# A change to a kernel

A Trainium2 kernel in Tile. Each change is traced through the code before it is run; then its result is given, and at the end why.

## The inputs

From the reference program:

~~~python
D_MODEL = 1024
BATCH = 1
SEQ = 1024
DEPTH = 1
DEC_BATCH = 1
DEC_SEQ = 32
PAST_LEN = 512
CHUNK = 64
N_PREV_CHUNKS = 8
BAND_PAST = N_PREV_CHUNKS * CHUNK
BAND = BAND_PAST + CHUNK
HEAD_DIM = 64
D_MIX = D_MODEL
D_A = D_MIX // 2
D_B = D_MIX - D_A
N_HEADS_A = D_A // HEAD_DIM
N_HEADS_B = D_B // HEAD_DIM
REL_CLIP = 128
SB_BLOCK = 128
D_PLE = 256
RMS_EPS = 1e-6
D_IN = 4 * D_A + 4 * D_B
ATTN_SCALE = HEAD_DIM ** -0.5
NEG_INF = -1e30
SPLIT_IDX = [int(v) for v in np.cumsum([D_A] * 4 + [D_B] * 4)[:-1]]
kernel_name = "hybrid_band_stickbreaking_stream_step"
_drawn_inputs = setup_inputs
def setup_inputs(seed: int = 0) -> dict:
    key = jax.random.key(seed)
    ks = jax.random.split(key, 16)
    f32 = jnp.float32
    la = min(BAND_PAST, PAST_LEN)
    nrm = lambda k, shape: jax.random.normal(k, shape, f32)
    return {
        "x_prompt": nrm(ks[0], (BATCH, SEQ, D_MODEL)),
        "x_sample": nrm(ks[1], (DEC_BATCH, DEC_SEQ, D_MODEL)),
        "p_prompt": nrm(ks[2], (DEPTH, BATCH, SEQ, D_PLE)),
        "p_sample": nrm(ks[3], (DEPTH, DEC_BATCH, DEC_SEQ, D_PLE)),
        "cache_a_k": nrm(ks[4], (DEPTH, DEC_BATCH, la, N_HEADS_A, HEAD_DIM)),
        "cache_a_v": nrm(ks[5], (DEPTH, DEC_BATCH, la, N_HEADS_A, HEAD_DIM)),
        "cache_b_k": nrm(ks[6], (DEPTH, DEC_BATCH, PAST_LEN, N_HEADS_B, HEAD_DIM)),
        "cache_b_v": nrm(ks[7], (DEPTH, DEC_BATCH, PAST_LEN, N_HEADS_B, HEAD_DIM)),
        "g_pre": 1.0 + 0.05 * nrm(ks[8], (DEPTH, D_MODEL)),
        "w_in": nrm(ks[9], (DEPTH, D_MODEL, D_IN)) * D_MODEL ** -0.5,
        "rel_bias": 0.1 * nrm(ks[10], (DEPTH, N_HEADS_A, 2 * REL_CLIP + 1)),
        "w_out": nrm(ks[11], (DEPTH, D_MIX, D_MODEL)) * D_MIX ** -0.5,
        "g_post": 1.0 + 0.05 * nrm(ks[12], (DEPTH, D_MODEL)),
        "w_ple": nrm(ks[13], (DEPTH, D_PLE, D_MODEL)) * D_PLE ** -0.5,
        "w_ple_gate": nrm(ks[14], (DEPTH, D_MODEL, D_MODEL)) * D_MODEL ** -0.5,
    }
def setup_inputs(seed=0):
    import zlib
    import numpy as np
    out = dict(_drawn_inputs(seed))
    spreads = {}
    factors = {'rel_bias': 6.319}
    for name, (base, spread) in spreads.items():
        noise = np.random.default_rng([zlib.crc32(name.encode()), seed]).standard_normal(out[name].shape)
        drawn = base * np.exp(spread * noise) if base else spread * noise
        out[name] = __import__('jax').numpy.asarray(drawn.astype(out[name].dtype))
    for name, factor in factors.items():
        out[name] = (out[name] * factor).astype(out[name].dtype)
    return out
~~~

## The kernel

This version passes the check below.

~~~python
from contextlib import ExitStack
import concourse.bass as bass
import concourse.tile as tile
from concourse import mybir
from concourse.masks import make_identity
from concourse._compat import with_exitstack
F32 = mybir.dt.float32
F32R = mybir.dt.float32r
AF = mybir.ActivationFunctionType
ALU = mybir.AluOpType
P = 128
D = 1024
SEQ = 1024
NS = 32
T = SEQ + NS
CH = 352
NCH = 3
KD = 8
PAST = 512
HD = 64
NEG = -1e30
EPS = 1e-6
SCALE = HD ** -0.5
NT = 9
def f(ap):
    return ap.bitcast(F32)
@with_exitstack
def stream_step(
    ctx: ExitStack, tc: tile.TileContext,
    x_prompt, x_sample, p_prompt, p_sample,
    cache_a_k, cache_a_v, cache_b_k, cache_b_v,
    g_pre, w_in, rel_bias, w_out, g_post, w_ple, w_gate,
    y_p, y_s, ak_p, av_p, bk_p, bv_p, ak_s, av_s, bk_s, bv_s,
):
    nc = tc.nc
    dma = nc.sync.dma_start
    const = ctx.enter_context(tc.tile_pool(name="const", bufs=1))
    dram = ctx.enter_context(tc.tile_pool(name="scratch", bufs=1, space=bass.MemoryType.DRAM))
    ps = ctx.enter_context(tc.tile_pool(name="ps", bufs=1, space=bass.MemoryType.PSUM))
    PS_BUFS = {"mm": 2, "S": 3, "T": 2, "PV": 1}
    def psum(tag, name):
        return ps.tile([P, 512], F32, tag=tag, name=name, bufs=PS_BUFS[tag])
    o_dr = [dram.tile([8, P, 2 * P], F32, tag=f"o_dr{g}", name=f"o_dr{g}") for g in range(4)]
    os_dr = dram.tile([8, P, NS], F32, tag="os_dr", name="os_dr")
    g_dr = dram.tile([8, P, T], F32, tag="g_dr", name="g_dr")
    r_dr = dram.tile([8, 768], F32, tag="r_dr", name="r_dr")
    ple_dr = dram.tile([T, D], F32, tag="ple_dr", name="ple_dr")
    small = ctx.enter_context(tc.tile_pool(name="small", bufs=1))
    wpool = ctx.enter_context(tc.tile_pool(name="wpool", bufs=1, side="right"))
    top = ExitStack()
    hnp = top.enter_context(tc.tile_pool(name="hnp", bufs=1, side="right"))
    hnh = [hnp.tile([P, KD, CH], F32R, tag=f"hnh{c}", name=f"hnh{c}") for c in range(NCH)]
    hnl = [hnp.tile([P, KD, CH], F32R, tag=f"hnl{c}", name=f"hnl{c}") for c in range(NCH)]
    at2 = top.enter_context(tc.tile_pool(name="at2", bufs=1, side="right"))
    at_stack = ExitStack()
    ident = const.tile([P, P], F32, tag="ident", name="ident")
    make_identity(nc, ident)
    halfp = const.tile([P, 1], F32, tag="halfp", name="halfp")
    nc.gpsimd.memset(halfp, -0.5)
    maskb = const.tile([P, P], F32, tag="maskb", name="maskb")
    nc.gpsimd.memset(maskb, 0.0)
    nc.gpsimd.affine_select(
        out=maskb, in_=maskb, pattern=[[-1, P]], base=0, channel_multiplier=1,
        compare_op=ALU.is_gt, fill=NEG,
    )
    masks = const.tile([P, NS], F32, tag="masks", name="masks")
    qsS = const.tile([P, 4, NS], F32, tag="qsS", name="qsS")
    ksS = const.tile([P, 4, NS], F32, tag="ksS", name="ksS")
    vsT = const.tile([NS, 4, P], F32, tag="vsT", name="vsT")
    at0 = ctx.enter_context(tc.tile_pool(name="at0", bufs=1))
    at = at_stack.enter_context(tc.tile_pool(name="at", bufs=1))
    opnd = [at0, at]
    def rstd_of(ms, name, n):
        r = small.tile([P, 1], F32, tag="rstd", name=name, bufs=4)
        nc.gpsimd.tensor_scalar(r[0:n], ms[0:n], EPS, None, ALU.add)
        nc.gpsimd.tensor_tensor(r[0:n], r[0:n], halfp[0:n], ALU.pow)
        return r
    NAMES = ["qA", "kA", "vA", "gA", "qB", "kB", "vB", "gB"]
    raws, loaded = {}, {}
    def load_w(j):
        if j >= len(order) or j in raws:
            return
        kind, p = order[j]
        c0 = NAMES.index(kind) * 512 + p * P
        raws[j] = []
        for kh in range(2):
            raw = wpool.tile([P, 4, P], F32, tag="wr", name=f"wr_{kind}{p}_{kh}", bufs=4)
            dma(raw, w_in[0, kh * 512:(kh + 1) * 512, c0:c0 + P].rearrange("(k p) c -> p k c", p=P))
            raws[j].append(raw)
    def ensure(j):
        if j >= len(order) or j in loaded:
            return
        load_w(j)
        kind, p = order[j]
        loaded[j] = []
        for kh in range(2):
            raw = raws[j][kh]
            hi = wpool.tile([P, 4, P], F32R, tag="wh", name=f"wh_{kind}{p}_{kh}", bufs=4)
            lo = wpool.tile([P, 4, P], F32R, tag="wl", name=f"wl_{kind}{p}_{kh}", bufs=4)
            nc.vector.tensor_copy(hi, raw)
            nc.gpsimd.tensor_tensor(lo, raw, f(hi), ALU.subtract)
            loaded[j].append((hi, lo))
    def load_x(t):
        n = min(P, T - t * P)
        xt = at.tile([P, D], F32, tag="om", name=f"x{t}", bufs=3)
        dma(xt[0:n], x_prompt[0, t * P:t * P + n, :] if t < 8 else x_sample[0])
        return xt, n
    HALF = [slice(0, 512), slice(512, 1024)]
    TURN = {(1, 0): "S", (1, 1): "S", (2, 0): "S", (2, 1): "PV"}
    def norm_tile(t, xt, n, gp):
        sq = at.tile([P, D], F32, tag="be", name=f"sq{t}", bufs=3)
        ms = small.tile([P, 1], F32, tag="ms", name=f"ms{t}", bufs=4)
        nc.scalar.activation(sq[0:n], xt[0:n], AF.Square, scale=1.0 / 32.0, accum_out=ms[0:n])
        r = rstd_of(ms, f"rs{t}", n)
        for kh in range(2):
            nc.vector.scalar_tensor_tensor(sq[0:n, HALF[kh]], xt[0:n, HALF[kh]], r[0:n], gp[0:n, HALF[kh]], ALU.mult, ALU.mult)
            pt = psum(TURN.get((t, kh), "T"), f"ptx{t}_{kh}")
            for k in range(4):
                nc.tensor.transpose(pt[:, k * P:k * P + n], sq[0:n, (kh * 4 + k) * P:(kh * 4 + k + 1) * P], ident[0:n, 0:n])
            src = pt.rearrange("p (k t) -> p k t", k=4)
            lo_t, end = t * P, t * P + n
            a = lo_t
            while a < end:
                c = a // CH
                b = min(end, (c + 1) * CH)
                dst = (slice(None), slice(kh * 4, kh * 4 + 4), slice(a - c * CH, b - c * CH))
                sv = src[:, :, a - lo_t:b - lo_t]
                nc.scalar.copy(hnh[c][dst], sv)
                nc.vector.tensor_tensor(hnl[c][dst], sv, f(hnh[c][dst]), ALU.subtract)
                a = b
    def bias_rows():
        rb = at.tile([8, 257], F32, tag="om", name="rb", bufs=3)
        dma(rb, rel_bias[0])
        R = at.tile([8, 768], F32, tag="be", name="R", bufs=3)
        nc.gpsimd.memset(R, 0.0)
        nc.vector.tensor_scalar(R[:, 256:768], R[:, 256:768], rb[:, 0:1], None, ALU.add)
        nc.vector.tensor_copy(R[:, 0:256], rb[:, 0:256][:, ::-1])
        dma(r_dr, R)
    def bias_src(h, rows, first, cols):
        base = r_dr[h:h + 1, 640 - first - cols:641 - first]
        return bass.AP(tensor=base.tensor, offset=base.offset, ap=[[1, rows], [1, cols]])
    KDh, KLD, Lq, V2 = {}, {}, {}, {}
    def halves(h):
        return slice(h * HD, (h + 1) * HD), slice((1 - h) * HD, (2 - h) * HD)
    def prep_k(nm, h, st):
        r, o = halves(h)
        kd = opnd[h].tile([P, SEQ], F32R, tag=f"kd{h}", name=f"kd{nm}{h}")
        kl = opnd[h].tile([P, SEQ], F32R, tag=f"kl{h}", name=f"kl{nm}{h}")
        nc.vector.tensor_copy(kd[r], st[r, 0:SEQ])
        nc.vector.tensor_tensor(kl[r], st[r, 0:SEQ], f(kd[r]), ALU.subtract)
        dma(f(kd[o]), f(kd[r]))
        dma(f(kl[o]), f(kl[r]))
        KDh[h], KLD[h] = kd, kl
    def prep_q(nm, h, st):
        r, o = halves(h)
        L = opnd[h].tile([P, SEQ], F32R, tag=f"L{h}", name=f"L{nm}{h}")
        nc.vector.tensor_copy(L[r], st[r, 0:SEQ])
        nc.vector.tensor_tensor(L[o], st[r, 0:SEQ], f(L[r]), ALU.subtract)
        Lq[h] = L
    def prep_v(nm, h, tok):
        r, o = halves(h)
        v2 = opnd[h].tile([P, 8, P], F32R, tag=f"v2{h}", name=f"v2{nm}{h}")
        nc.vector.tensor_copy(v2[:, :, r], tok[:, 0:8, r])
        nc.vector.tensor_tensor(v2[:, :, o], tok[:, 0:8, r], f(v2[:, :, r]), ALU.subtract)
        V2[h] = v2
    def sidx(ab, p):
        return (0 if ab == "A" else 4) + p
    def token_major(ab, p, src, nm, b0):
        out = at2.tile([P, NT, P], F32, tag="tok", name=f"{nm}t{ab}{p}", bufs=2)
        for g0 in range(b0, 8, 4):
            pt = psum("T", f"pt{nm}{ab}{p}_{g0}")
            for b in range(4):
                nc.tensor.transpose(pt[:, b * P:(b + 1) * P], src[:, (g0 + b) * P:(g0 + b + 1) * P], ident)
            nc.scalar.copy(out[:, g0:g0 + 4, :], pt.rearrange("p (b c) -> p b c", b=4))
        pt = psum("T", f"pt{nm}{ab}{p}_s")
        nc.tensor.transpose(pt[0:NS, 0:P], src[:, SEQ:T], ident)
        nc.scalar.copy(out[0:NS, 8, :], pt[0:NS, 0:P])
        return out
    def cache_out(ab, p, tok, o_p, o_s):
        b0 = 4 if ab == "A" else 0
        h2 = slice(2 * p, 2 * p + 2)
        dma(o_p[0, 0, :, h2, :].rearrange("(b p) h d -> p b (h d)", p=P), tok[:, b0:8, :])
        dma(o_s[0, 0, :, h2, :].rearrange("p h d -> p (h d)"), tok[0:NS, 8, :])
    src_of = {}
    def col_steps(j):
        kind, p = order[j]
        ab, k = kind[1], kind[0]
        n = sidx(ab, p)
        box = {}
        steps = []
        def mms(c, part):
            if part == 0:
                if c == 0:
                    ensure(j)
                    ensure(j + 1)
                    if k != "g":
                        box["st"] = at2.tile([P, T], F32, tag="stg", name=f"st{kind}{p}", bufs=3)
                box["acc"] = psum("mm", f"mm_{kind}{p}_{c}")[:, 0:CH]
            acc = box["acc"]
            hi, lo = loaded[j][part // 2]
            for kk in range(part % 2 * 2, part % 2 * 2 + 2):
                kg = part // 2 * 4 + kk
                for q, (a, b) in enumerate(((hi, hnh), (hi, hnl), (lo, hnh))):
                    nc.tensor.matmul(acc, a[:, kk, :], b[c][:, kg, :], start=(kg == 0 and q == 0), stop=(kg == KD - 1 and q == 2))
            if part < 3:
                return
            cs = slice(c * CH, (c + 1) * CH)
            if k == "g":
                sg = at2.tile([P, CH], F32, tag="sg", name=f"sg{kind}{p}_{c}", bufs=2)
                nc.scalar.activation(sg, acc, AF.Sigmoid)
                nc.vector.tensor_tensor(sg, acc, sg, ALU.mult)
                dma(g_dr[n, :, cs], sg)
            elif k == "q":
                nc.scalar.activation(box["st"][:, cs], acc, AF.Copy, scale=SCALE)
            else:
                nc.scalar.copy(box["st"][:, cs], acc)
        for c in range(NCH):
            for part in range(4):
                steps.append((0.9, lambda c=c, part=part: mms(c, part)))
        def after_q():
            src_of["q", ab, p] = box["st"]
            nc.gpsimd.tensor_scalar(qsS[:, n % 4, :], box["st"][:, SEQ:T], 1.0, 1.0, ALU.mult, ALU.mult)
        def after_k():
            src_of["k", ab, p] = box["st"]
            nc.gpsimd.tensor_scalar(ksS[:, n % 4, :], box["st"][:, SEQ:T], 1.0, 1.0, ALU.mult, ALU.mult)
        def out_k():
            tok = token_major(ab, p, box["st"], "k", 4 if ab == "A" else 0)
            cache_out(ab, p, tok, *((ak_p, ak_s) if ab == "A" else (bk_p, bk_s)))
        def after_v():
            tok = token_major(ab, p, box["st"], "v", 0)
            src_of["v", ab, p] = tok
            nc.gpsimd.tensor_scalar(vsT[:, n % 4, :], tok[0:NS, 8, :], 1.0, 1.0, ALU.mult, ALU.mult)
            cache_out(ab, p, tok, *((av_p, av_s) if ab == "A" else (bv_p, bv_s)))
        if k == "q":
            steps.append((0.0, after_q))
        elif k == "k":
            steps.append((0.0, after_k))
            steps.append((1.0, out_k))
        elif k == "v":
            steps.append((1.0, after_v))
        return steps
    def attention(ab, p, h):
        nm = f"{ab}{p}{h}"
        state = {}
        box = {}
        def begin():
            if ab == "A":
                bias = at2.tile([P, 640], F32, tag="bias", name=f"bias{nm}", bufs=2)
                dma(bias, bias_src(2 * p + h, P, 0, 640))
                nc.gpsimd.memset(bias[0:HD, 0:HD], NEG)
                nc.gpsimd.memset(bias[HD:P, 576:640], NEG)
                box["bias"] = bias
        def lo_block(i):
            return max(0, i - 4) if ab == "A" else 0
        def scores(i):
            L, kd, kl = Lq[h], KDh[h], KLD[h]
            b0 = lo_block(i)
            n = (i + 1 - b0) * P
            k0 = b0 * P
            cut = [0, n] if n <= 512 else [0, n // 2, n]
            w0 = at.tile([P, SEQ + 1], F32, tag="om", name=f"om{nm}_{i}", bufs=3)
            w1 = at.tile([P, SEQ], F32, tag="be", name=f"be{nm}_{i}", bufs=3)
            pieces = []
            for j in range(len(cut) - 1):
                s = psum("S", f"S{nm}_{i}_{j}")[:, 0:cut[j + 1] - cut[j]]
                lhs = L[:, i * P:(i + 1) * P]
                ks = slice(k0 + cut[j], k0 + cut[j + 1])
                nc.tensor.matmul(s, lhs, kd[:, ks], start=True, stop=False)
                nc.tensor.matmul(s, lhs, kl[:, ks], start=False, stop=True)
                pieces.append((cut[j], cut[j + 1], s))
            if ab == "B":
                a, b, s = pieces[-1]
                dg = s[:, b - a - P:b - a]
                nc.vector.tensor_tensor(dg, dg, maskb, ALU.add)
                nc.gpsimd.memset(w0[:, n:n + 1], 1.0)
                for a, b, s in pieces:
                    nc.scalar.activation(w0[:, a:b], s, AF.Sigmoid, scale=-1.0)
                for a, b, s in pieces:
                    nc.scalar.activation(w1[:, a:b], s, AF.Sigmoid)
                rev = w0[:, 1:n + 1][:, ::-1]
                nc.vector.tensor_tensor_scan(rev, rev, rev, 1.0, ALU.mult, ALU.bypass)
                nc.gpsimd.tensor_tensor(w1[:, 0:n], w1[:, 0:n], w0[:, 1:n + 1], ALU.mult)
            else:
                m = small.tile([P, 4], F32, tag="stat", name=f"stat{nm}_{i}", bufs=6)
                for j, (a, b, s) in enumerate(pieces):
                    nc.vector.tensor_tensor_reduce(
                        w0[:, a:b], s, box["bias"][:, n - b:n - a][:, ::-1], 1.0,
                        -3e38 if j == 0 else m[:, j - 1:j], ALU.add, ALU.max, m[:, j:j + 1])
                last = len(pieces) - 1
                nc.vector.tensor_scalar(m[:, 2:3], m[:, last:last + 1], -1.0, None, ALU.mult)
                nc.scalar.activation(w1[:, 0:n], w0[:, 0:n], AF.Exp, bias=m[:, 2:3], accum_out=m[:, 3:4])
                nc.vector.reciprocal(m[:, 3:4], m[:, 3:4])
                nc.gpsimd.tensor_scalar(w1[:, 0:n], w1[:, 0:n], m[:, 3:4], 1.0, ALU.mult, ALU.mult)
            state[i] = w1
        wT = {}
        def weights_t(i):
            g, q = i // 2, (i % 2) * P
            gb = lo_block(2 * g)
            if g not in wT:
                ng = 2 * g + 2 - gb
                wT[g] = [
                    (at.tile([P, 4, 2 * P], F32R, tag="wTh", name=f"wTh{nm}_{g}_{j}", bufs=4),
                     at.tile([P, 4, 2 * P], F32R, tag="wTl", name=f"wTl{nm}_{g}_{j}", bufs=4))
                    for j in range((ng + 3) // 4)
                ]
            b0 = lo_block(i)
            w1 = state.pop(i)
            b = b0
            while b <= i:
                j = (b - gb) // 4
                e = min(i + 1, gb + 4 * (j + 1))
                m = e - b
                pt = psum("T", f"ptw{nm}_{i}_{j}")
                for x in range(m):
                    nc.tensor.transpose(pt[:, x * P:(x + 1) * P], w1[:, (b - b0 + x) * P:(b - b0 + x + 1) * P], ident)
                hi, lo = wT[g][j]
                o = b - gb - 4 * j
                src = pt[:, 0:m * P].rearrange("p (b c) -> p b c", b=m)
                nc.scalar.copy(hi[:, o:o + m, q:q + P], src)
                nc.vector.tensor_tensor(lo[:, o:o + m, q:q + P], src, f(hi[:, o:o + m, q:q + P]), ALU.subtract)
                b = e
        def values(g):
            v2 = V2[h]
            gb = lo_block(2 * g)
            acc = psum("PV", f"PV{nm}_{g}")[:, 0:2 * P]
            order = [2 * g] + [b for b in range(gb, 2 * g + 2) if b != 2 * g]
            n = 0
            for b in order:
                c0 = P if b > 2 * g else 0
                c1 = P if b < lo_block(2 * g + 1) else 2 * P
                for half in range(2):
                    w = wT[g][(b - gb) // 4][half]
                    nc.tensor.matmul(acc[:, c0:c1], v2[:, b, :], w[:, (b - gb) % 4, c0:c1],
                                     start=(n == 0), stop=(n == 2 * len(order) - 1))
                    n += 1
            r = slice(h * HD, (h + 1) * HD)
            o = slice((1 - h) * HD, (2 - h) * HD)
            ot = at.tile([P, 2 * P], F32, tag="ot", name=f"ot{nm}_{g}", bufs=3)
            nc.scalar.copy(ot[r], acc[o])
            nc.vector.tensor_tensor(ot[r], acc[r], ot[r], ALU.add)
            dma(o_dr[g][sidx(ab, p), r, :], ot[r])
        def cost(i):
            return i + 1 - lo_block(i)
        out = {("B",): (0.0, begin)}
        for i in range(8):
            out["S", i] = (0.107 * cost(i), lambda i=i: scores(i))
            out["T", i] = (0.107 * cost(i), lambda i=i: weights_t(i))
        for g in range(4):
            out["V", g] = (0.107 * (2 * g + 2 - lo_block(2 * g)) * 2, lambda g=g: values(g))
        return out
    def sample_attention(ab, gi):
        nm = f"s{ab}{gi}"
        ck, cv = (cache_a_k, cache_a_v) if ab == "A" else (cache_b_k, cache_b_v)
        h4 = slice(4 * gi, 4 * gi + 4)
        s0 = sidx(ab, 2 * gi)
        m0 = s0 % 4
        NK = PAST + NS
        bx = {}
        def load():
            Kc = at.tile([P, 4, 256], F32, tag="be", name="Kc" + nm, bufs=3)
            dma(Kc, ck[0, 0, :, h4, :].rearrange("(b p) h d -> p b (h d)", p=P))
            if ab == "A":
                bias = at2.tile([P, NK], F32, tag="bias", name="bias" + nm, bufs=2)
                for h in range(4):
                    dma(bias[h * NS:(h + 1) * NS, :], bias_src(4 * gi + h, NS, 0, NK))
                bx["bias"] = bias
            bx["Kc"] = Kc
        def queries():
            Qf = at.tile([P, 2, P], F32, tag="ot", name="Qf" + nm, bufs=3)
            Qh = at.tile([P, 2, P], F32R, tag="ot", name="Qh" + nm, bufs=3)
            Ql = at.tile([P, 2, P], F32R, tag="ot", name="Ql" + nm, bufs=3)
            nc.gpsimd.memset(Qf, 0.0)
            for a in range(2):
                for h in range(2):
                    r = slice(h * HD, (h + 1) * HD)
                    nc.vector.tensor_copy(Qf[r, a, (2 * a + h) * NS:(2 * a + h + 1) * NS], qsS[r, m0 + a, :])
            nc.vector.tensor_copy(Qh, Qf)
            nc.vector.tensor_tensor(Ql, Qf, f(Qh), ALU.subtract)
            Kh = at.tile([P, 2, PAST], F32R, tag="wTh", name="Kh" + nm, bufs=4)
            Kl = at.tile([P, 2, PAST], F32R, tag="wTl", name="Kl" + nm, bufs=4)
            Knh = small.tile([P, 2, NS], F32R, tag="Knh", name="Knh" + nm)
            Knl = small.tile([P, 2, NS], F32R, tag="Knl", name="Knl" + nm)
            for a in range(2):
                pt = psum("T", f"ptk{nm}{a}")
                for b in range(4):
                    nc.tensor.transpose(pt[:, b * P:(b + 1) * P], bx["Kc"][:, b, a * P:(a + 1) * P], ident)
                nc.scalar.copy(Kh[:, a, :], pt)
                nc.vector.tensor_tensor(Kl[:, a, :], pt, f(Kh[:, a, :]), ALU.subtract)
            new = ksS[:, m0:m0 + 2, :]
            nc.vector.tensor_copy(Knh, new)
            nc.vector.tensor_tensor(Knl, new, f(Knh), ALU.subtract)
            bx.update(Qh=Qh, Ql=Ql, Kh=Kh, Kl=Kl, Knh=Knh, Knl=Knl)
        def scores():
            cut = [(0, PAST, "K"), (PAST, NK, "Kn")]
            pieces = []
            for a0, b0, kn in cut:
                s = psum("S", f"S{nm}{kn}")[:, 0:b0 - a0]
                n = 0
                for a in range(2):
                    for q, k in (("Qh", "h"), ("Qh", "l"), ("Ql", "h")):
                        nc.tensor.matmul(s, bx[q][:, a, :], bx[kn + k][:, a, :], start=(n == 0), stop=(n == 5))
                        n += 1
                pieces.append((a0, b0, s))
            w0 = at.tile([P, SEQ + 1], F32, tag="om", name="w0" + nm, bufs=3)
            w1 = at.tile([P, SEQ], F32, tag="be", name="w1" + nm, bufs=3)
            if ab == "B":
                a0, b0, s = pieces[1]
                nc.vector.tensor_tensor(s, s, masks, ALU.add)
                nc.gpsimd.memset(w0[:, NK:NK + 1], 1.0)
                for a0, b0, s in pieces:
                    nc.scalar.activation(w0[:, a0:b0], s, AF.Sigmoid, scale=-1.0)
                for a0, b0, s in pieces:
                    nc.scalar.activation(w1[:, a0:b0], s, AF.Sigmoid)
                rev = w0[:, 1:NK + 1][:, ::-1]
                nc.vector.tensor_tensor_scan(rev, rev, rev, 1.0, ALU.mult, ALU.bypass)
                nc.gpsimd.tensor_tensor(w1[:, 0:NK], w1[:, 0:NK], w0[:, 1:NK + 1], ALU.mult)
            else:
                m = small.tile([P, 4], F32, tag="stat", name="stat" + nm, bufs=6)
                for j, (a0, b0, s) in enumerate(pieces):
                    nc.vector.tensor_tensor_reduce(
                        w0[:, a0:b0], s, bx["bias"][:, NK - b0:NK - a0][:, ::-1], 1.0,
                        -3e38 if j == 0 else m[:, 0:1], ALU.add, ALU.max, m[:, j:j + 1])
                nc.vector.tensor_scalar(m[:, 2:3], m[:, 1:2], -1.0, None, ALU.mult)
                nc.scalar.activation(w1[:, 0:NK], w0[:, 0:NK], AF.Exp, bias=m[:, 2:3], accum_out=m[:, 3:4])
                nc.vector.reciprocal(m[:, 3:4], m[:, 3:4])
                nc.gpsimd.tensor_scalar(w1[:, 0:NK], w1[:, 0:NK], m[:, 3:4], 1.0, ALU.mult, ALU.mult)
            bx["w1"] = w1
            Vc = at.tile([P, 4, 256], F32, tag="be", name="Vc" + nm, bufs=3)
            dma(Vc, cv[0, 0, :, h4, :].rearrange("(b p) h d -> p b (h d)", p=P))
            bx["Vc"] = Vc
        def weights():
            w1 = bx["w1"]
            wh = at.tile([P, 5, P], F32R, tag="wTh", name="wh" + nm, bufs=4)
            wl = at.tile([P, 5, P], F32R, tag="wTl", name="wl" + nm, bufs=4)
            pt = psum("T", f"ptw{nm}")
            for b in range(4):
                nc.tensor.transpose(pt[:, b * P:(b + 1) * P], w1[:, b * P:(b + 1) * P], ident)
            src = pt.rearrange("p (b c) -> p b c", b=4)
            nc.scalar.copy(wh[:, 0:4, :], src)
            nc.vector.tensor_tensor(wl[:, 0:4, :], src, f(wh[:, 0:4, :]), ALU.subtract)
            pt = psum("T", f"ptx{nm}")
            nc.tensor.transpose(pt[0:NS, 0:P], w1[:, PAST:NK], ident)
            nc.scalar.copy(wh[0:NS, 4, :], pt[0:NS, 0:P])
            nc.vector.tensor_tensor(wl[0:NS, 4, :], pt[0:NS, 0:P], f(wh[0:NS, 4, :]), ALU.subtract)
            Vh = at.tile([P, 4, 256], F32R, tag="wTh", name="Vh" + nm, bufs=4)
            Vl = at.tile([P, 4, 256], F32R, tag="wTl", name="Vl" + nm, bufs=4)
            Vnh = small.tile([NS, 256], F32R, tag="Vnh", name="Vnh" + nm)
            Vnl = small.tile([NS, 256], F32R, tag="Vnl", name="Vnl" + nm)
            nc.vector.tensor_copy(Vh, bx["Vc"])
            nc.vector.tensor_tensor(Vl, bx["Vc"], f(Vh), ALU.subtract)
            vn = vsT[:, m0:m0 + 2, :].rearrange("p a c -> p (a c)")
            nc.vector.tensor_copy(Vnh, vn)
            nc.vector.tensor_tensor(Vnl, vn, f(Vnh), ALU.subtract)
            bx.update(wh=wh, wl=wl, Vh=Vh, Vl=Vl, Vnh=Vnh, Vnl=Vnl)
        def values():
            acc = psum("PV", f"PV{nm}")[:, 0:256]
            n = 0
            for b in range(5):
                for w, v in (("wh", "h"), ("wh", "l"), ("wl", "h")):
                    if b < 4:
                        nc.tensor.matmul(acc, bx[w][:, b, :], bx["V" + v][:, b, :], start=(n == 0), stop=False)
                    else:
                        nc.tensor.matmul(acc, bx[w][0:NS, b, :], bx["Vn" + v], start=False, stop=(n == 14))
                    n += 1
            Dg = small.tile([NS, 256], F32, tag="sD", name="D" + nm)
            for h in range(4):
                src = acc[h * NS:(h + 1) * NS, h * HD:(h + 1) * HD]
                (nc.scalar.copy if h % 2 else nc.vector.tensor_copy)(Dg[:, h * HD:(h + 1) * HD], src)
            bx["Dg"] = Dg
        def out():
            pt = psum("T", f"pto{nm}")
            for a in range(2):
                nc.tensor.transpose(pt[:, a * NS:(a + 1) * NS], bx["Dg"][:, a * P:(a + 1) * P], ident[0:NS, 0:NS])
            Os = small.tile([P, 2, NS], F32, tag="sO", name="O" + nm)
            nc.vector.tensor_copy(Os, pt[:, 0:2 * NS].rearrange("p (a q) -> p a q", a=2))
            for a in range(2):
                dma(os_dr[s0 + a], Os[:, a, :])
        return [(0.0, load), (0.9, queries), (2.0, scores), (0.5, weights), (1.6, values), (0.2, out)]
    def load_square(src, k, hi, lo, nm, cols, eng):
        raw = wpool.tile([P, 512], F32, tag="wr", name=f"{nm}r{k}_{cols.start}", bufs=4)
        dma(raw, src[0, k * P:(k + 1) * P, cols])
        nc.vector.tensor_copy(hi, raw)
        eng.tensor_tensor(lo, raw, f(hi), ALU.subtract)
    def rows_of(t):
        return t * P, min(P, T - t * P)
    def ple_steps(load_wo):
        W = {}
        def weights():
            for k in range(2):
                for q in range(2):
                    hi = wpool.tile([P, 512], F32R, tag="wh", name=f"wph{k}{q}", bufs=4)
                    lo = wpool.tile([P, 512], F32R, tag="wl", name=f"wpl{k}{q}", bufs=4)
                    load_square(w_ple, k, hi, lo, "wp", HALF[q], nc.gpsimd)
                    W[k, q] = (hi, lo)
        box = {}
        def inputs(t):
            t0, n = rows_of(t)
            pp = fa.tile([P, 256], F32, tag="pp", name=f"pp{t}", bufs=2)
            dma(pp[0:n], p_prompt[0, 0, t0:t0 + n, :] if t < 8 else p_sample[0, 0])
            pt = psum("T", f"ptp{t}")
            for k in range(2):
                nc.tensor.transpose(pt[:, k * P:k * P + n], pp[0:n, k * P:(k + 1) * P], ident[0:n, 0:n])
            src = pt[:, 0:256].rearrange("p (k t) -> p k t", k=2)[:, :, 0:n]
            ph = fa.tile([P, 2, P], F32R, tag="ph", name=f"ph{t}", bufs=2)
            pl = fa.tile([P, 2, P], F32R, tag="pl", name=f"pl{t}", bufs=2)
            nc.scalar.copy(ph[:, :, 0:n], src)
            nc.vector.tensor_tensor(pl[:, :, 0:n], src, f(ph[:, :, 0:n]), ALU.subtract)
            out = fa.tile([P, D], F32, tag="h1", name=f"ple{t}", bufs=2)
            box[t] = (ph, pl, out)
        def product(t, q):
            t0, n = rows_of(t)
            ph, pl, out = box[t]
            acc = psum("mm", f"ple{t}_{q}")[0:n]
            i = 0
            for k in range(2):
                hi, lo = W[k, q]
                for a, b in ((ph, hi), (ph, lo), (pl, hi)):
                    nc.tensor.matmul(acc, a[:, k, 0:n], b, start=(i == 0), stop=(i == 5))
                    i += 1
            nc.scalar.copy(out[0:n, HALF[q]], acc)
            if q == 1:
                dma(ple_dr[t0:t0 + n, :], out[0:n])
        steps = [(0.0, weights), (0.0, load_wo), (3.0, lambda: inputs(0))]
        for t in range(NT):
            if t + 1 < NT:
                steps.append((0.2, lambda t=t: inputs(t + 1)))
            for q in range(2):
                steps.append((1.3, lambda t=t, q=q: product(t, q)))
        return steps
    pairs = [("A", p) for p in range(4)] + [("B", p) for p in range(4)]
    gates = [("gA", p) for p in range(4)] + [("gB", p) for p in range(4)]
    share = {3: 0, 4: 2, 5: 2, 6: 2, 7: 2}
    order = []
    span = []
    for n in range(-1, 8):
        a = len(order)
        if n < 7:
            ab, p = pairs[n + 1]
            order += [(k + ab, p) for k in "kqv"]
        for _ in range(share.get(n, 0)):
            order.append(gates.pop(0))
        span.append((a, len(order)))
    done = set()
    prep = {}
    for n, (ab, p) in enumerate(pairs):
        for h in range(2):
            for k, fn in (("k", prep_k), ("q", prep_q), ("v", prep_v)):
                prep[n, h, k] = lambda ab=ab, p=p, h=h, k=k, fn=fn: fn(f"{ab}{p}", h, src_of[k, ab, p])
    def prepare():
        for key in list(prep):
            n, h, k = key
            before = ("V", n - 1, h, 3) if k == "v" else ("S", n - 1, h, 7)
            if (k, *pairs[n]) in src_of and (n == 0 or before in done):
                prep.pop(key)()
    def attention_stream():
        units = [(n, h, i) for n in range(8) for h in range(2)
                 for i in (range(7, -1, -1) if (n, h) == (7, 1) else range(8))]
        first_i = {(n, h): 7 if (n, h) == (7, 1) else 0 for n in range(8) for h in range(2)}
        heads = {(n, h): attention(*pairs[n], h) for n in range(8) for h in range(2)}
        seq = {(n, h): [] for n in range(8) for h in range(2)}
        def put(n, key, at_n):
            m, h = key[0], key[1]
            t, fn = heads[m, h][key[2:]]
            name = (key[2], m, h, key[3] if len(key) > 3 else 0)
            def run():
                fn()
                done.add(name)
            need = None
            if key[2] == "S" and key[3] == first_i[m, h]:
                need = [(m, h, "k"), (m, h, "q")]
            if key[2] == "V" and key[3] == first_i[m, h] // 2:
                need = [(m, h, "v")]
            seq[at_n].append((t, run, need))
        for u in range(len(units) + 3):
            at_n = units[min(u, len(units) - 1)][0:2]
            if u >= 2:
                at_n = units[min(u - 2, len(units) - 1)][0:2]
            if u < len(units):
                n, h, i = units[u]
                if i == first_i[n, h]:
                    put(n, (n, h, "B"), at_n)
                put(n, (n, h, "S", i), at_n)
            if 2 <= u < len(units) + 2:
                n, h, i = units[u - 2]
                put(n, (n, h, "T", i), at_n)
            if 3 <= u:
                n, h, i = units[u - 3]
                if i % 2 != first_i[n, h] % 2:
                    put(n, (n, h, "V", i // 2), at_n)
        return seq
    def weave(att, den):
        ta = sum(x[0] for x in att) or 1.0
        td = sum(x[0] for x in den) or 1.0
        ia = idn = 0
        pa = pd = 0.0
        while ia < len(att) or idn < len(den):
            take_a = ia < len(att) and (idn >= len(den) or pa / ta <= pd / td)
            if take_a and att[ia][2] and any(x in prep for x in att[ia][2]):
                assert idn < len(den)
                take_a = False
            if take_a:
                att[ia][1]()
                pa += att[ia][0]
                ia += 1
            else:
                den[idn][1]()
                pd += den[idn][0]
                idn += 1
            prepare()
    SAMPLE_AT = {True: [1, 11, 16, 24, 30, 35], False: [0, 5, 9, 13, 16, 19]}
    def with_sample(att, steps):
        out = list(att)
        for at_, st in reversed(list(zip(SAMPLE_AT[len(att) > 30], steps))):
            out.insert(at_, (st[0], st[1], None))
        return out
    GPRE = at.tile([P, D], F32, tag="wTl", name="gpre", bufs=4)
    xs = {0: load_x(0), 1: load_x(1)}
    dma(GPRE, g_pre[0:1, :].to_broadcast([P, D]))
    xs[2] = load_x(2)
    load_w(0)
    load_w(1)
    for t in range(2):
        norm_tile(t, *xs.pop(t), GPRE)
    ensure(0)
    norm_tile(2, *xs.pop(2), GPRE)
    ensure(1)
    first = [col_steps(j) for j in range(3)]
    for c in range(NCH):
        if c + 1 < NCH:
            for t in range(3 * c + 3, 3 * c + 6):
                norm_tile(t, *load_x(t), GPRE)
        for j in range(2):
            for st in first[j][4 * c:4 * c + 4]:
                st[1]()
    bias_rows()
    for h in range(4):
        dma(masks[h * NS:(h + 1) * NS, :], maskb[0:NS, 0:NS])
    for j in range(2):
        for st in first[j][12:]:
            st[1]()
            prepare()
    for st in first[2]:
        st[1]()
        prepare()
    seq = attention_stream()
    for n in range(8):
        den = []
        for j in range(*span[n + 1]):
            den += col_steps(j)
        att = seq[n, 0] + (seq[n, 1] if n < 7 else [])
        if n % 2 == 1:
            att = with_sample(att, sample_attention(pairs[n][0], pairs[n][1] // 2))
        weave(att, den)
    top.close()
    fa = ctx.enter_context(tc.tile_pool(name="fa", bufs=1, side="right"))
    woh = fa.tile([P, KD, D], F32R, tag="woh", name="woh")
    wol = fa.tile([P, KD, D], F32R, tag="wol", name="wol")
    GP = fa.tile([P, D], F32, tag="GP", name="GP")
    def load_wo():
        for k in range(KD):
            for q in range(2):
                load_square(w_out, k, woh[:, k, HALF[q]], wol[:, k, HALF[q]], "wo", HALF[q], nc.gpsimd)
        dma(GP, g_post[0:1, :].to_broadcast([P, D]))
    weave(seq[7, 1], ple_steps(load_wo))
    at_stack.close()
    fb = ctx.enter_context(tc.tile_pool(name="fb", bufs=1))
    wgh = fb.tile([P, KD, D], F32R, tag="wgh", name="wgh")
    wgl = fb.tile([P, KD, D], F32R, tag="wgl", name="wgl")
    TILES = [7, 6, 5, 8, 4, 3, 2, 1, 0]
    par = {t: x % 2 for x, t in enumerate(TILES)}
    def put_parts(hl, q, src, n):
        up = hl[0][q][:, :, 0:n]
        dn = hl[0][q][:, :, n:2 * n] if n < P else hl[1][q][:, :, 0:n]
        nc.scalar.copy(up, src)
        nc.vector.tensor_tensor(dn, src, f(up), ALU.subtract)
    def product(acc_tag, name, hl, W, n, cols):
        wh, wl = W
        if n == P:
            acc = psum(acc_tag, name)[:, 0:cols.stop - cols.start]
            ops = ((hl[0], wh), (hl[0], wl), (hl[1], wh))
            m = P
        else:
            acc = psum(acc_tag, name)[0:2 * n, 0:cols.stop - cols.start]
            ops = ((hl[0], wh), (hl[0], wl))
            m = 2 * n
        i, last = 0, KD * len(ops) - 1
        for k in range(KD):
            for a, b in ops:
                nc.tensor.matmul(acc, a[k // 4][:, k % 4, 0:m], b[:, k, cols], start=(i == 0), stop=(i == last))
                i += 1
        return acc
    def joined(acc, pool, name, n):
        if n == P:
            return acc
        y = pool.tile([P, 512], F32, tag="join", name=name, bufs=2)
        nc.scalar.copy(y[0:n], acc[n:2 * n])
        nc.vector.tensor_tensor(y[0:n], acc[0:n], y[0:n], ALU.add)
        return y[0:n]
    def out_load(t):
        t0, n = rows_of(t)
        oT = fa.tile([P, KD, P], F32, tag="oT", name=f"oT{t}", bufs=2)
        osrc = o_dr[t // 2][:, :, t % 2 * P:t % 2 * P + P] if t < 8 else os_dr
        dma(oT[:, :, 0:n], osrc.rearrange("k p t -> p k t"))
        xt = fa.tile([P, D], F32, tag="x2", name=f"x2_{t}", bufs=1)
        dma(xt[0:n], x_prompt[0, t0:t0 + n, :] if t < 8 else x_sample[0])
        tags = (("kd0", "kl0"), ("L0", "v20"))[par[t]]
        both = [at0.tile([P, KD, P], F32R, tag=tg, name=f"o{tg}_{t}") for tg in tags]
        hl = [[x[:, 0:4, :], x[:, 4:8, :]] for x in both]
        for q in range(2):
            ks = slice(q * 4, q * 4 + 4)
            gT = fa.tile([P, 4, P], F32, tag="gT", name=f"gT{t}_{q}", bufs=2)
            dma(gT[:, :, 0:n], g_dr[ks, :, t0:t0 + n].rearrange("k p t -> p k t"))
            nc.gpsimd.tensor_tensor(oT[:, ks, 0:n], oT[:, ks, 0:n], gT[:, :, 0:n], ALU.mult)
            put_parts(hl, q, oT[:, ks, 0:n], n)
        return xt, hl
    class Tile:
        pass
    def out_half(o, t, q, xt, hl):
        t0, n = rows_of(t)
        if q == 0:
            o.ms = small.tile([P, 2], F32, tag="ms2", name=f"ms2_{t}", bufs=2)
            o.h1 = fa.tile([P, D], F32, tag="h1", name=f"h1_{t}", bufs=2)
            o.y = []
        y = product("mm", f"y{t}_{q}", hl, (woh, wol), n, HALF[q])
        y = joined(y, fb, f"yj{t}_{q}", n)
        nc.scalar.activation(o.h1[0:n, HALF[q]], y, AF.Square, scale=1.0 / 32.0, accum_out=o.ms[0:n, q:q + 1])
        o.y.append(y)
        if q == 0:
            return
        nc.gpsimd.tensor_tensor(o.ms[0:n, 0:1], o.ms[0:n, 0:1], o.ms[0:n, 1:2], ALU.add)
        r = rstd_of(o.ms[:, 0:1], f"r2_{t}", n)
        for q in range(2):
            nc.vector.scalar_tensor_tensor(o.h1[0:n, HALF[q]], o.y[q], r[0:n], GP[0:n, HALF[q]], ALU.mult, ALU.mult)
            nc.gpsimd.tensor_tensor(o.h1[0:n, HALF[q]], o.h1[0:n, HALF[q]], xt[0:n, HALF[q]], ALU.add)
    def turn(o, t):
        t0, n = rows_of(t)
        o.pl = fb.tile([P, D], F32, tag="pl2", name=f"pl2_{t}", bufs=1)
        dma(o.pl[0:n], ple_dr[t0:t0 + n, :])
        o.parts = [[wpool.tile([P, 4, P], F32R, tag=tg, name=f"h{tg}{t}_{q}", bufs=4) for q in range(2)] for tg in ("wh", "wl")]
        for q in range(2):
            pt = psum("T", f"pth{t}_{q}")
            for k in range(4):
                nc.tensor.transpose(pt[:, k * P:k * P + n], o.h1[0:n, (q * 4 + k) * P:(q * 4 + k + 1) * P], ident[0:n, 0:n])
            src = pt.rearrange("p (k t) -> p k t", k=4)[:, :, 0:n]
            put_parts(o.parts, q, src, n)
    def gate_out(o, t, last):
        t0, n = rows_of(t)
        step = 256 if last else 512
        for c0 in range(0, D, step):
            cols = slice(c0, c0 + step)
            ot = fb.tile([P, 512], F32, tag="o2", name=f"o2_{t}_{c0}", bufs=2)[0:n, 0:step]
            gt = product("S", f"gt{t}_{c0}", o.parts, (wgh, wgl), n, cols)
            gt = joined(gt, fb, f"gj{t}_{c0}", n)
            nc.scalar.activation(ot, gt, AF.Sigmoid)
            nc.vector.tensor_tensor(ot, ot, o.pl[0:n, cols], ALU.mult)
            eng = nc.vector if last else nc.gpsimd
            eng.tensor_tensor(ot, ot, o.h1[0:n, cols], ALU.add)
            dma(y_p[0, t0:t0 + n, cols] if t < 8 else y_s[0][:, cols], ot)
    nxt = out_load(TILES[0])
    for k in range(KD):
        for q in range(2):
            load_square(w_gate, k, wgh[:, k, HALF[q]], wgl[:, k, HALF[q]], "wg", HALF[q], nc.gpsimd if q else nc.vector)
    prev = None
    for x, t in enumerate(TILES):
        cur = nxt
        if x + 1 < NT:
            nxt = out_load(TILES[x + 1])
        o = Tile()
        out_half(o, t, 0, *cur)
        if prev is not None:
            turn(*prev)
        out_half(o, t, 1, *cur)
        if prev is not None:
            gate_out(*prev, False)
        prev = (o, t)
    turn(*prev)
    gate_out(*prev, True)
_INS = [
    "x_prompt", "x_sample", "p_prompt", "p_sample",
    "cache_a_k", "cache_a_v", "cache_b_k", "cache_b_v",
    "g_pre", "w_in", "rel_bias", "w_out", "g_post", "w_ple", "w_ple_gate",
]
_OUTS = [
    (1, 1024, 1024), (1, 32, 1024),
    (1, 1, 512, 8, 64), (1, 1, 512, 8, 64),
    (1, 1, 1024, 8, 64), (1, 1, 1024, 8, 64),
    (1, 1, 32, 8, 64), (1, 1, 32, 8, 64),
    (1, 1, 32, 8, 64), (1, 1, 32, 8, 64),
]
def kernel(**inputs):
    import numpy as _np
    import concourse.bacc as _bacc
    import concourse.tile as _tile
    from concourse.bass_utils import run_bass_kernel_spmd as _run
    nc = _bacc.Bacc("TRN2", target_bir_lowering=False, num_devices=1, dynamic_dma_scratch_size=1024)
    arrays, args = {}, []
    for name in _INS:
        a = _np.ascontiguousarray(inputs[name])
        arrays[f"in_{name}_dram"] = a
        args.append(nc.dram_tensor(f"in_{name}_dram", a.shape, mybir.dt.from_np(a.dtype), kind="ExternalInput").ap())
    for i, shape in enumerate(_OUTS):
        args.append(nc.dram_tensor(f"out_{i}_dram", shape, F32, kind="ExternalOutput").ap())
    with _tile.TileContext(nc) as tc:
        stream_step(tc, *args)
    r = _run(nc, [arrays], core_ids=[0])
    return tuple(r.results[0][f"out_{i}_dram"] for i in range(len(_OUTS)))
~~~

## The check

Each version is built for the chip and then run in the instruction-level simulator with its race detector on. The run must end, and the outputs must be finite and agree with the reference within bounds. A version can fail by a data race, a semaphore race, a deadlock, NaN or inf, wrong values, a read of memory that it has not written, or a refusal by the build. The simulator fills memory that was never written with NaN and refuses most reads of bytes that still belong to an earlier tile. Tile gives a tile its slot at its first write; tiles of one tag take their slots in the order in which the code first writes them, while other ready work may be reordered; a deadlock over slots is found when the kernel is built.

## Change 1, to the kernel above

~~~diff
--- before.py
+++ after.py
@@ -493,10 +493,16 @@
                     load_square(w_ple, k, hi, lo, "wp", HALF[q], nc.gpsimd)
                     W[k, q] = (hi, lo)
         box = {}
+        pps = {}
+        def load_p(t):
+            t0, n = rows_of(t)
+            pps[t] = fa.tile([P, 256], F32, tag="pp", name=f"pp{t}", bufs=3)
+            dma(pps[t][0:n], p_prompt[0, 0, t0:t0 + n, :] if t < 8 else p_sample[0, 0])
         def inputs(t):
             t0, n = rows_of(t)
-            pp = fa.tile([P, 256], F32, tag="pp", name=f"pp{t}", bufs=2)
-            dma(pp[0:n], p_prompt[0, 0, t0:t0 + n, :] if t < 8 else p_sample[0, 0])
+            pp = pps.pop(t)
+            if t + 2 < NT:
+                load_p(t + 2)
             pt = psum("T", f"ptp{t}")
             for k in range(2):
                 nc.tensor.transpose(pt[:, k * P:k * P + n], pp[0:n, k * P:(k + 1) * P], ident[0:n, 0:n])
@@ -520,7 +526,7 @@
             nc.scalar.copy(out[0:n, HALF[q]], acc)
             if q == 1:
                 dma(ple_dr[t0:t0 + n, :], out[0:n])
-        steps = [(0.0, weights), (0.0, load_wo), (3.0, lambda: inputs(0))]
+        steps = [(0.0, lambda: (load_p(0), load_p(1))), (0.0, weights), (4.0, lambda: None), (0.2, lambda: inputs(0)), (0.0, load_wo)]
         for t in range(NT):
             if t + 1 < NT:
                 steps.append((0.2, lambda t=t: inputs(t + 1)))
~~~

### Trace

1. The diff, hunk by hunk.
 - Hunk 1 adds the dict `pps` and `load_p(t)`. The tile `pp{t}` (tag "pp", pool `fa`, [P, 256] F32) goes from `bufs=2` to `bufs=3`. `inputs(t)` now takes its tile with `pps.pop(t)` and issues `load_p(t + 2)`.
 - Hunk 2 reorders `steps`: `load_p(0), load_p(1)`, `weights`, an empty step of cost 4.0, `inputs(0)`, then `load_wo`. `load_wo` writes woh, wol and GP through tag "wr".

2. Is every `pps.pop(t)` preceded by its load? The first den step fills 0 and 1. `inputs(0)` pops 0 and loads 2; `inputs(1)` pops 1 and loads 3; `inputs(4)` pops 4 and loads 6; `inputs(6)` pops 6 and loads 8. `inputs(7)` and `inputs(8)` load nothing, since `t + 2 < NT` fails. Each key is written once and popped once, and `weave` takes den steps in list order.

3. Can the "pp" slots deadlock? At `inputs(t)` the live tiles are t, t+1 and t+2, which is three tiles on three slots. Tile t+2 reuses the slot of t-1, whose last readers are the transposes of `inputs(t-1)`, earlier in code and dependent on nothing later. For t = 8 only `pp[0:n]` with n = 32 is written, and `pp[0:n, ...]` is all that is read. Nothing waits in a circle.

4. Does the moved `load_wo` disturb the wpool tags? `weights` takes four "wh" and four "wl" slots and holds them in `W`. `load_wo` takes only "wr" slots, each freed after its `tensor_copy` and subtract, and writes woh/wol directly. `inputs(0)` in between uses ph, pl and h1 of `fa` and a "T" bank. woh, wol and GP are first read in `out_half`, after the weave has ended. No "wr" slot is held across the move.

5. Does the empty step upset `weave`? The sum `td` changes, so only the interleaving shifts. The assertion `idn < len(den)` concerns keys still in `prep`; the (7,1) keys need `("S", 6, 1, 7)` and `("V", 6, 1, 3)`, which are put in seq (6,1) or the start of (7,0), both run before this weave. `lambda: None` emits nothing.

6. The third "pp" slot adds 1,024 bytes per partition to `fa`, which lives until the end. Does it fit? In bytes, with small tiles padded to 32:
 - const: ident 512, halfp 32, maskb 512, masks 128, qsS 512, ksS 512, vsT 2048 = 4,256.
 - small: rstd 128, ms 128, stat 192, ms2 64, Knh and Knl 512, Vnh and Vnl 2048, sD 1024, sO 256 = 4,352.
 - at0: kd0, kl0, L0, v20 at 4096 = 16,384.
 - wpool: wr, wh, wl, four of 2048 each = 24,576.
 - fa: woh and wol 65,536, GP 4096, pp 3072, ph 2048, pl 2048, h1 8192, oT 8192, x2 4096, gT 4096 = 101,376.

7. While `at` is open: kd1, kl1, L1, v21 16,384; om 3 x 4128 = 12,384; be 12,288; ot 3072; wTh and wTl 32,768; together 76,896. Total 4,256 + 4,352 + 16,384 + 24,576 + 101,376 + 76,896 = 227,840.

8. After `at_stack.close()`, `fb` opens: wgh and wgl 65,536, pl2 4096, join 4096, o2 4096 = 77,824. Total 4,256 + 4,352 + 16,384 + 24,576 + 101,376 + 77,824 = 228,768. Before the change it was 227,744.

9. The limit: the Trainium skill's SBUF page gives 224 KiB active per partition, 229,376 bytes, less the DMA-descriptor scratch, 16 KiB as a rule. Here `dynamic_dma_scratch_size=1024` sets it, leaving 228,352 if it counts bytes per partition like the 16 KiB. The earlier version fits with 608 to spare. The new one exceeds by 416. Could the padding alone be the excess? Unpadded, const is 4,228 and small 3,984, giving 228,372, still 20 over. So the last phase does not fit on that reading of the scratch.

10. Does any tag of `fa` shrink away by then? The pool is entered on `ctx` and holds all its tags, "pp" included, until the kernel ends; "h1", "oT", "x2" and "gT" are needed alongside `fb`.

11. Weighing: order, slots and liveness of the new prefetch hold. The space of `fa` beside `fb` is over by a few hundred bytes, and that would be met at build, before any run. The remaining doubt is how the scratch is charged; without that charge 608 bytes would be free. The forecast is a refusal for lack of SBUF space.

Verdict before the run: the build refuses it (chance of passing: 17 in 100).

### Result

The version was refused by the build.

~~~text
ValueError: Not enough space for pool "fb" with 76 kb per partition, max_allocated=0 in MemoryType.SB. There was 75.4375 kb per partition left
  Pool allocated at kernel.py:672
  line 810, in kernel: stream_step(tc, *args)
~~~

## Trying a fix

Steps 8 and 9 found it: "fb" asks for 76 kb, the 77,824 bytes of step 8, and 75.4375 kb, 77,248 bytes, is left: 576 short, against the 416 counted. Placing "pp" in `at`, closed before `fb` opens, keeps `bufs=3` and frees 3,072 bytes.

~~~diff
--- before.py
+++ after.py
@@ -497,5 +497,5 @@
         def load_p(t):
             t0, n = rows_of(t)
-            pps[t] = fa.tile([P, 256], F32, tag="pp", name=f"pp{t}", bufs=3)
+            pps[t] = at.tile([P, 256], F32, tag="pp", name=f"pp{t}", bufs=3)
             dma(pps[t][0:n], p_prompt[0, 0, t0:t0 + n, :] if t < 8 else p_sample[0, 0])
         def inputs(t):
~~~

Beside `fb`, 3,072 bytes come free against 576 missing. While `at` and `fa` are both open, the sum stays 227,840. The new risk is `at` beside `hnp` and `at2`: 223,872 plus 3,072 is 226,944, under the 228,192 that the message implies. Every read of "pp" comes before `at_stack.close()`. A deadlock or race hidden by the refusal remains possible but unlikely, because each load reuses only an already read slot. Chance of passing: 91 in 100.

The patched version passed the check.

The run confirms that "pp" in `at` lets every pool fit and that the outputs agree, with no race or deadlock found; the patched version was not run on a chip. The patch cures the fault, keeping the third slot and the early loads. Tag "ph" or "pl", also last read in this weave and 2,048 bytes each, could by the same count have moved instead; neither move was run.

## Why change 1 failed

A pool must fit in the space left by every pool still open: this comes from the message, and the sizes come from the code. `fa` is entered on `ctx`, so it holds its slots past the last read in `inputs(8)`. Before the change two "pp" slots left 78,272 bytes, and that margin of 448 protected the same lines.

On a chip. The build refuses this version, so no program exists and nothing reaches a chip.

The trace in hindsight. The forecast was right, and by the real cause: steps 6 to 9 put the third "pp" slot in `fa` beside `fb` and found the total too large. Step 9 is false in its margins: "with 608 to spare" is 448, "exceeds by 416" is 576, and "still 20 over" is 180. The listed tile sums recount correctly; 160 bytes less were available than step 9 assumed, and the message does not say where they went. Step 9 rested on a guess about how `dynamic_dma_scratch_size=1024` is charged. The result settles the doubt in step 11: the 608 free bytes it allowed for do not exist. The conclusions of steps 2 to 5, on loads, slots and weaving, agree with the code, and the run of the patched version, which keeps that order, bears them out. Two details are wrong. Step 1 has `load_wo` write GP through tag "wr", but GP is loaded by a direct `dma(GP, ...)`. Step 4 has woh first read in `out_half`, but the subtract in `load_square` already reads it as `f(hi)`. Neither changes the slot argument.

To carry over. When a change deepens a tag in a pool, add up in bytes every phase in which other pools are open beside it, even if the deepened tag is no longer used there.
